# A change to a kernel

A Trainium2 kernel in raw Bass. Each change is traced through the code before it is run; then its result is given, and at the end why.

## The inputs

From the reference program:

~~~python
D_MODEL = 1024
BATCH = 1
SEQ = 512
DEPTH = 1
DEC_BATCH = 8
DEC_SEQ = 8
PAST_LEN = 1024
PAGE_SIZE = 128
HEAD_DIM = 64
MIX_WIDTH = D_MODEL
GROUP_WIDTH = MIX_WIDTH // 4
N_GROUP_HEADS = GROUP_WIDTH // HEAD_DIM
H_RWKV = N_GROUP_HEADS
H_FOX = N_GROUP_HEADS
H_MOBA = N_GROUP_HEADS
H_SB = N_GROUP_HEADS
H_ATT = H_FOX + H_MOBA + H_SB
RWKV_DECAY_RANK = 64
RWKV_A_RANK = 64
RWKV_GATE_RANK = 128
N_RWKV_COLS = 3 * GROUP_WIDTH + RWKV_DECAY_RANK + RWKV_A_RANK + RWKV_GATE_RANK
N_IN = N_RWKV_COLS + 3 * H_ATT * HEAD_DIM + H_FOX
D_FF = 4 * D_MODEL
MOBA_BLOCK = 256
MOBA_TOPK = 3
Q_BLOCK = 128
MOBA_Q_BLOCK = 64
RMS_EPS = 1e-6
RWKV_GN_EPS = 64e-5
RWKV_DECAY_OFFSET = 0.5
FORGET_BIAS = 3.0
POOL_NUM = 5
POOL_DEN = 4
kernel_name = 'hybrid_rwkv7_fox_moba_stickbreaking_step'
~~~

The reference program's inputs, by name, type and shape:

~~~text
x_prompt: float32 [1, 512, 1024]
x_sample: float32 [8, 8, 1024]
cache_kv: float32 [1, 80, 128, 2, 12, 64]
cache_logf: float32 [1, 80, 128, 4]
state_wkv: float32 [1, 8, 4, 64, 64]
state_shift: float32 [1, 8, 1024]
page_table: int32 [8, 8]
attn_norm: float32 [1, 1024]
w_in: float32 [1, 1024, 3332]
rwkv_mu: float32 [1, 1024]
rwkv_w0: float32 [1, 256]
rwkv_w_up: float32 [1, 64, 256]
rwkv_a0: float32 [1, 256]
rwkv_a_up: float32 [1, 64, 256]
rwkv_g_up: float32 [1, 128, 256]
rwkv_k_k: float32 [1, 256]
rwkv_k_a: float32 [1, 256]
rwkv_r_k: float32 [1, 4, 64]
rwkv_gn_w: float32 [1, 256]
rwkv_gn_b: float32 [1, 256]
q_norm: float32 [1, 8, 64]
k_norm: float32 [1, 8, 64]
b_forget: float32 [1, 4]
w_out: float32 [1, 1024, 1024]
mlp_norm: float32 [1, 1024]
w_mlp_up: float32 [1, 1024, 4096]
w_mlp_down: float32 [1, 4096, 1024]
~~~

## The kernel

This version passes the check below. Parts that the changes do not touch are left out, as marked.

~~~python
from contextlib import ExitStack
import numpy as np
import concourse.bass as bass
from concourse import mybir
F32 = mybir.dt.float32
I32 = mybir.dt.int32
F32R = mybir.dt.float32r
ALU = mybir.AluOpType
ACT = mybir.ActivationFunctionType
AX = mybir.AxisListType
D = 1024
SEQ, DB, DT = 512, 8, 8
NS = DB * DT
T = SEQ + NS
PAST, PAGE = 1024, 128
NPG = PAST // PAGE
HD = 64
H_ATT = 12
AW = H_ATT * HD
# ... lines 20 to 25 left out
NEG = -1e30
SP_MAX = 30.0
RMS_EPS = 1e-6
GN_EPS = 64e-5
DECAY = -float(np.exp(-0.5))
KEYS = PAST + NS
BLK = 256
NBLK = PAST // BLK
C_AN, C_MN, C_MU, C_W0, C_A0, C_KK, C_KA, C_RK, C_GW, C_GB, C_QN = 0, 8, 16, 24, 26, 28, 30, 32, 34, 36, 38
C_BM = 44
C_BF = 52
N_PRM = 56
K_ID, K_ONE, K_CAU, K_STR, K_ID64 = 0, 128, 256, 384, 512
# ... lines 39 to 46 stand in the diff
    p = np.arange(128)
    cst = np.zeros((128, N_CST), np.float32)
    cst[:, K_ID:K_ID + 128] = np.eye(128)
    cst[:, K_ONE:K_ONE + 128] = (p[:, None] // 64 == p[None, :] // 64)
    cst[:, K_CAU:K_CAU + 128] = np.where(p[None, :] <= p[:, None], 0, NEG)
    cst[:, K_STR:K_STR + 128] = np.where(p[None, :] < p[:, None], 0, NEG)
    q = p % 64
    t = np.arange(64)
    cst[:, K_ID64:K_ID64 + 64] = (q[:, None] == t[None, :])
    rc = np.zeros((128, N_RC), np.float32)
    same = q[:, None] // DT == t[None, :] // DT
    for at, keep in ((R_SU, q[:, None] < t[None, :]), (R_IU, q[:, None] <= t[None, :])):
        for c in range(NCH):
            rc[:, at + c * CH:at + (c + 1) * CH] = keep if c < NCH - 1 else keep & same
    def level(a, b, m):
        return (a // (2 * m) == b // (2 * m)) & (a // m % 2 == 1) & (b // m % 2 == 0)
    for n, m in enumerate((2, 4, 8, 16, 32)):
        rc[:, R_LEV + n * 64:R_LEV + (n + 1) * 64] = level(t[None, :], q[:, None], m)
    rc[:, R_L1:R_L1 + 64] = level(q[:, None], t[None, :], 1)
    rc[:, R_L1T:R_L1T + 64] = level(t[None, :], q[:, None], 1)
    for b in range(DB):
# ... lines 68 to 85 stand in the diff
def build(nc, d, o):
    ctx = ExitStack()
    with ctx:
        def sb(name, shape, dt=F32):
            return ctx.enter_context(nc.sbuf_tensor(name, shape, dt))
        def sem(name):
            return ctx.enter_context(nc.semaphore(name))
        cst = sb("cst", [128, N_CST])
        rc = sb("rc", [128, N_RC])
        prm = sb("prm", [128, N_PRM])
        NW = 3
        VQ = sb("VQ", [128, 7680])
# ... lines 98 to 100 left out
        with ExitStack() as before:
            W, HM, QK, AR = (before.enter_context(nc.sbuf_tensor(n, shape, F32)) for n, shape in (
# ... lines 103 to 114 left out
        PS = ctx.enter_context(nc.psum_tensor("PS", [128, 8 * 512], F32))
        ident = cst[:, K_ID:K_ID + 128]
        ones_head = cst[:, K_ONE:K_ONE + 128]
        hT = HM
        mixT = HM
        qT, kT = QK[:, 0:6, :], QK[:, 6:12, :]
        xin = VQ[:, 0:5 * D].rearrange("p (t c) -> p t c", t=5)
        V = VQ[:, 0:5 * AW].rearrange("p (t c) -> p t c", t=5)
# ... lines 123 to 131 left out
        ARf = AR[:, :, :].rearrange("p a c -> p (a c)")
# ... lines 133 to 151 left out
        nmax = small[:, 192:200]
        rsum = small[:, 200:208]
        rinv = small[:, 208:216]
        gate = small[:, 216:220]
        gsel = small[:, 220:224]
        gmin = small[:, 224:226]
        onec = small[:, 226:227]
        lfx = small[0:NS, 228:260]
        X4 = VQ[:, 5 * AW:]
        S0 = X4[:, 0:1024].rearrange("p (a b i) -> p a b i", a=2, b=DB)
# ... lines 162 to 174 stand in the diff
            nonlocal w0
            ap = Wf[:, w0:w0 + n]
            w0 += n
            return ap.rearrange(shape_str, **kw) if shape_str else ap
        cb = wpart(4 * SEQ, "p (h k) -> p h k", h=4)
        P4 = wpart(4 * 512, "p (r k) -> p r k", r=4)
        Pp = [P4[:, r, :] for r in range(4)] + [X4[:, 3136:3648]]
        PTp = wpart(2 * 512, "p (r k) -> p r k", r=2)
        Ya = wpart(2 * AW, "p (r k) -> p r k", r=2)
        T1p = wpart(2 * 512, "p (r k) -> p r k", r=2)
        T2p = wpart(520)
# ... lines 186 to 198 stand in the diff
        uf = X6[:, 2 * T:4 * T].rearrange("p (r t) -> p r t", r=2)
        in_const = sem("in_const")
        in_resid = sem("in_resid")
# ... lines 202 to 210 left out
        stored = sem("stored")
# ... lines 212 to 222 left out
        qkv_ev = sem("qkv_ev")
# ... lines 224 to 253 left out
        rw_done = sem("rw_done")
# ... lines 255 to 269 left out
        pv_ps = sem("pv_ps")
        pv_ev = sem("pv_ev")
        mt_ps = sem("mt_ps")
# ... lines 273 to 296 stand in the diff
        x2_std = sem("x2_std")
        x2s_ready = sem("x2s_ready")
        h2_ps = sem("h2_ps")
# ... lines 300 to 308 left out
        w_lo = sem("w_lo")
        y_ps = sem("y_ps")
        y_ready = sem("y_ready")
# ... lines 312 to 319 stand in the diff
        w_dn = d["w_mlp_down"][0].rearrange("(k p) c -> p k c", p=128)
        QC = 384
# ... lines 322 to 366 left out
        def page_at(eng, n):
            return bass.ds(eng.value_load(pt_sb[0:1, n:n + 1], min_val=0, max_val=d["cache_kv"].shape[1] - 1), 1)
# ... lines 369 to 377 left out
        UNITS = [(qt, h) for qt in range(4) for h in range(H_ATT)]
# ... lines 379 to 383 left out
        for n in range(len(STEPS)):
# ... lines 385 to 387 left out
            elif n >= R_AHEAD:
                done = (n - R_AHEAD + 1) * A_BESIDE // (len(STEPS) - R_AHEAD)
                ORDER += [("A", i) for i in range((n - R_AHEAD) * A_BESIDE // (len(STEPS) - R_AHEAD), done)]
# ... lines 391 to 396 stand in the diff
            for i, (t0, nr) in enumerate(TILES):
                sp.dma_start(xin[0:nr, i, :], xrows(i)).then_inc(in_x[i], 16)
            sp.dma_start(cst[:, :], d["cst"]).then_inc(in_const, 16)
            sp.dma_start(prm[:, :], d["prm"]).then_inc(in_const, 16)
            sp.dma_start(small[:, 128:192], d["shift0"]).then_inc(in_const, 16)
            sp.dma_start(pt_sb[:, :], d["page_table"].rearrange("(o b) n -> o (b n)", o=1)).then_inc(in_const, 16)
            sp.dma_start(rc[:, :], d["rc"]).then_inc(in_rc, 16)
            def load_w(n):
                if n >= NW:
                    sp.wait_ge(*used(n - NW))
                sp.dma_start(wview(n), pieces[n]).then_inc(in_w[n % NW], 16)
            def load_mlp(q):
                if q >= 2:
                    sp.wait_ge(w_hi, q - 1)
                    sp.wait_ge(w_lo, q - 1)
                sp.dma_start(mlp_view(Wraw, q), mlp[q]).then_inc(in_raw[q % 2], 16)
            for n in range(NW):
                load_w(n)
            sp.wait_ge(xT_ps, 5)
            sp.dma_start(lora[:, 0:256], d["lora_wa"]).then_inc(in_lora, 16)
            sp.dma_start(lora[:, 256:512], d["rwkv_g_up"][0]).then_inc(in_lora, 16)
            sp.dma_start(knorm, d["k_norm"].rearrange("l h d -> l (h d)").to_broadcast([128, 512])).then_inc(in_kn, 16)
            for n in range(NW, P_OUT):
                load_w(n)
            sp.wait_ge(qkv_ps, 30)
            sp.dma_start(Wf[:, w0 - N_PC:w0], d["pcst"]).then_inc(in_pc, 16)
            sp.wait_ge(tr_ps, 20)
            sp.wait_ge(k_out, 16 * 10)
            sp.dma_start(X4[:, 0:1024], d["s0"]).then_inc(in_s0, 16)
            sp.wait_ge(in_const, 16 * 4)
            for n in range(DB * NPG):
# ... lines 428 to 452 stand in the diff
            for q in range(2, NM):
                load_mlp(q)
            for i, (t0, nr) in enumerate(TILES):
                sp.wait_ge(y_ready, 16 + i)
                sp.dma_start(orows("y", i, 0, D), x2[0:nr, i, :]).then_inc(y_stored, 16)
            sp.wait_ge(y_stored, 16 * 5)
            sp.wait_ge(stored, 16 * (5 + 5 + 2))
            sp.wait_ge(k_out, 16 * 10)
            sp.wait_ge(shift_out, 16 * 2)
        @block.gpsimd
        def _(pool):
# ... lines 464 to 466 left out
            for g in (2, 3):
                pool.wait_ge(qk_normed, 5 * (g + 1))
                for i, (t0, nr) in enumerate(TILES):
                    c0 = (g - 2) * QC
                    pool.dma_start(orows("kv", i, c0, c0 + QC), ring[0:nr, g % 2, i, :]).then_inc(k_out, 16)
            pool.wait_ge(qkv_ev, 30)
            for i, (t0, nr) in enumerate(TILES):
                pool.dma_start(orows("kv", i, AW, 2 * AW), V[0:nr, i, :]).then_inc(stored, 16)
            pool.wait_ge(logf_ready, 1)
            for i, (t0, nr) in enumerate(TILES):
                pool.dma_start(orows("logf", i, 0, 4), logf[0:nr, 4 * i:4 * i + 4]).then_inc(stored, 16)
            pool.wait_ge(rw_done, 1)
# ... lines 479 to 489 stand in the diff
            pe.wait_ge(in_const, 16 * 4)
            for i, (t0, nr) in enumerate(TILES):
# ... lines 492 to 495 left out
                for k in range(KT):
                    last = turn(PS[:, base + k * 128:base + k * 128 + nr], xs[0:nr, i, k * 128:(k + 1) * 128],
                                ident[0:nr, 0:nr])
# ... lines 499 to 531 left out
            def head_sums(j0, slot_n):
                for a in range(2):
# ... lines 534 to 536 left out
                    src = slot(slot_n)[:, a, :]
# ... lines 538 to 549 left out
            for j in range(6):
                if j >= 2:
                    pe.wait_ge(lora_ev, j - 1)
                rows = (slice(0, 64), slice(64, 128), slice(0, 128))[j // 2]
# ... lines 554 to 589 left out
            def rwkv_products():
# ... lines 591 to 649 left out
                for a in range(2):
                    base = begin("Y", a, "U")
                    for c in range(NCH):
# ... lines 653 to 655 left out
                        if c == 8:
                            for h in (slice(0, 64), slice(64, 128)):
                                for b in range(DB):
                                    c0 = SEQ + b * DT
# ... lines 660 to 695 left out
            def scores(u):
                qt, h = UNITS[u]
                nk = (qt + 1) * 128
                if u >= 2:
                    pe.wait_ge(s_ev, u - 1)
                rows = slice(64 * (h % 2), 64 * (h % 2) + 64)
# ... lines 702 to 712 left out
            def times_v(u):
# ... lines 714 to 717 left out
                c0 = 7 * 512
# ... lines 719 to 722 left out
            def turn_y(qt):
                pe.wait_ge(pv_ev, min(12 * (qt + 1) + 1, NU))
                for n in range(2):
                    if 2 * qt + n:
                        pe.wait_ge(mt_ev, 2 * qt + n)
                    for j in range(3):
                        c0 = (3 * n + j) * 128
# ... lines 730 to 732 left out
            for what, i in ORDER:
                if what == "R":
                    next(rwkv)
                elif what == "L":
                    log_sums(i)
                elif what == "A":
# ... lines 739 to 744 left out
                        times_v(i - 7)
                    if i < NU:
# ... lines 747 to 831 stand in the diff
                for t, (t0, nr) in enumerate(TILES):
                    n = g * 5 + t
                    if n >= 8:
                        pe.wait_ge(o_ev, n - 7)
                    for k in range(KT):
                        last = mm(PS[0:nr, (n % 8) * 512:(n % 8 + 1) * 512], mixT[:, k, t0:t0 + nr],
# ... lines 838 to 900 left out
        def _(act):
            steps = [0]
            def link(ins):
                steps[0] += 1
                ins.then_inc(a_step, 1)
                act.wait_ge(a_step, steps[0])
# ... lines 907 to 916 left out
            def take(g):
                for t, (t0, nr) in enumerate(TILES):
# ... lines 919 to 921 left out
                    src = PS[0:nr, (n % 4) * 512:(n % 4) * 512 + QC]
# ... lines 923 to 944 left out
            for j in range(6):
                act.wait_ge(lora_ps, j + 1)
                dst = halves(slot((8, 9, 10)[j // 2])[:, j % 2, :])
# ... lines 948 to 969 left out
            def attend(i):
                u = i - 6
                if 0 <= u < NU:
                    nk = (UNITS[u][0] + 1) * 128
# ... lines 974 to 984 left out
                if 0 <= u < NU:
                    nk = (UNITS[u][0] + 1) * 128
                    bias = nmax[:, u % 8:u % 8 + 1]
                    x = Pp[u % NP_][:, 0:nk]
                    if is_sb(u):
                        n_sb[0] += 1
                        act.wait_ge(sb_in, n_sb[0])
                        f(x, x, ACT.Exp, bias=bias).then_inc(p_out, 1)
                    else:
                        act.wait_ge(a_in, u + 1)
                        f(x, x, ACT.Exp, bias=bias, accum_out=rsum[:, u % 8:u % 8 + 1]).then_inc(p_out, 1)
                u = i - 2
                if is_sb(u):
                    t1 = T1p[:, u % 2, 0:(UNITS[u][0] + 1) * 128]
                    act.wait_ge(a_in, u + 1)
                    link(f(t1, t1, ACT.Exp))
                    f(t1, t1, ACT.Ln, bias=1.0).then_inc(a_mid, 1)
            for what, i in ORDER:
                if what == "A":
                    attend(i)
                elif (what, i) == ("L", 2):
                    for h in range(4):
                        act.wait_ge(cb_ps, h + 1)
                        f(cb[:, h, :], PS[:, (4 + h) * 512:(5 + h) * 512], ACT.Copy).then_inc(cb_ready, 1)
                elif (what, i) == ("G", 0):
# ... lines 1010 to 1066 stand in the diff
                if q >= 2:
                    act.wait_ge(*mlp_used(q - 2))
                act.wait_ge(in_raw[q % 2], 16 * (q // 2 + 1))
                f(WH[:, q % 2, :], Wraw[:, q % 2, :], ACT.Copy).then_inc(w_hi, 1)
# ... lines 1071 to 1073 left out
            for i, (t0, nr) in enumerate(TILES):
                act.wait_ge(o_ev, 6 + i)
                f(xs[0:nr, i, :], x2[0:nr, i, :], ACT.Square, accum_out=ssq[0:nr, i:i + 1]).then_inc(x2_ssq, 1)
                act.wait_ge(x2_ssq, i + 1)
                f(rstd[:, i:i + 1], ssq[:, i:i + 1], ACT.Sqrt, scale=1.0 / D, bias=eps).then_inc(x2_std, 1)
            for i, (t0, nr) in enumerate(TILES):
                act.wait_ge(h2_f, i + 1)
                f(h2H[:, :, t0:t0 + nr], h2f[:, i % 2, :, 0:nr], ACT.Copy).then_inc(h2_hi, 1)
# ... lines 1082 to 1099 left out
        def _(dve):
            steps = [0]
            def link(ins):
                steps[0] += 1
                ins.then_inc(v_step, 1)
                dve.wait_ge(v_step, steps[0])
            tt, ts, stt = nc.vector.tensor_tensor, nc.vector.tensor_scalar, nc.vector.scalar_tensor_tensor
            copy, red, recip = nc.vector.tensor_copy, nc.vector.tensor_reduce, nc.vector.reciprocal
            MUL, ADD, SUB, MAX, MIN = ALU.mult, ALU.add, ALU.subtract, ALU.max, ALU.min
# ... lines 1109 to 1142 left out
            for m in range(8):
                ins = stt(xm[:, m, :], xm[:, m, :], col(C_MU + m), pT[:, m, :], MUL, ADD)
# ... lines 1145 to 1164 left out
            def norm_scale(g):
# ... lines 1166 to 1168 left out
                for t, (t0, nr) in enumerate(TILES):
                    x = ring[0:nr, g % 2, t, 0:nh * HD]
                    x3 = x.rearrange("p (h c) -> p h c", c=HD)
                    ins = tt(x3, x3, qrs[0:nr, t, 0:nh].unsqueeze(2).to_broadcast([nr, nh, HD]), MUL)
# ... lines 1173 to 1280 left out
            def rwkv_steps():
# ... lines 1282 to 1342 left out
                for c in range(1, 8):
# ... lines 1344 to 1346 left out
                    dst = chunked(5)[:, :, c + 1, :] if c < 7 else sfin
                    tt(dst, src, chunked(3)[:, :, c, :], ADD).then_inc(c_ev, 1)
                    yield
                for a in range(2):
                    src = take("U", a)
# ... lines 1352 to 1363 left out
                for a in range(2):
                    link(tt(S0[:, a], S0[:, a], pc[:, a, 8:16].unsqueeze(2).to_broadcast([128, DB, 64]), MUL))
                    src = take("SS", a)
# ... lines 1367 to 1393 left out
            def front(u):
                qt, h = UNITS[u]
                nk = (qt + 1) * 128
# ... lines 1397 to 1412 left out
            def mid(u):
                qt, h = UNITS[u]
                nk = (qt + 1) * 128
# ... lines 1416 to 1423 left out
            def take_out(u):
# ... lines 1425 to 1428 left out
                src = PS[:, 7 * 512:7 * 512 + 64]
                dst = Ya[:, qt % 2, h * HD:(h + 1) * HD]
# ... lines 1431 to 1434 left out
                else:
                    copy(dst, src).then_inc(pv_ev, 1)
            rwkv, norm = rwkv_steps(), rwkv_end()
            for what, i in ORDER:
                if what == "R":
                    next(rwkv)
                elif what == "L":
                    log_sums(i)
                elif what == "G" and i:
                    next(norm)
                elif what == "A":
# ... lines 1446 to 1448 left out
                        front(i - 1)
                    if 0 <= i - 7 < NU:
                        take_out(i - 7)
# ... lines 1452 to 1526 stand in the diff
                t0, nr = TILES[t]
                dve.wait_ge(o_ps, n + 1)
                x = x2[0:nr, t, g * 512:(g + 1) * 512]
                tt(x, x, PS[0:nr, (n % 8) * 512:(n % 8 + 1) * 512], ADD).then_inc(o_ev, 1)
# ... lines 1531 to 1575 left out
def kernel(**inputs):
# ... lines 1577 to 1579 left out
    cst, rc, sc, pcst = constants()
# ... lines 1581 to 1594 left out
    arrays.update(cst=cst, rc=rc, sc=sc, pcst=pcst, prm=prm)
# ... lines 1596 to 1613 left out
~~~

## The check

Each version is built for the chip and then run in the instruction-level simulator with its race detector on. The run must end, and the outputs must be finite and agree with the reference within bounds. A version can fail by a data race, a semaphore race, a deadlock, NaN or inf, wrong values, a read of memory that it has not written, or a refusal by the build. The simulator fills memory that was never written with NaN and refuses most reads of bytes that still belong to an earlier tile.

## Change 1, to the kernel above

~~~diff
--- before.py
+++ after.py
@@ -39,8 +39,9 @@
 N_CST = 576
 R_SU, R_IU, R_LEV, R_L1, R_L1T, R_BM = 0, 576, 1152, 1472, 1536, 1600
 N_RC = 2112
-S_MASK, S_HB, S_IOTA, S_QBD = 0, 512, 768, 772
+S_MASK, S_HB, S_IOTA, S_QBD = 0, 256, 512, 516
 N_SC = S_QBD
+NG_B = 4
 R_AHEAD, A_BESIDE = 12, 44
 N_PC = 512 + 64
 def constants():
@@ -68,18 +69,19 @@
         rc[:, R_BM + b * 64:R_BM + (b + 1) * 64] = (t // DT == b)
     sc = np.zeros((128, N_SC), np.float32)
     pcst = np.zeros((128, N_PC), np.float32)
-    r = p % DT
-    strict = (p // 32 == 2)
-    for b in range(DB):
-        own = t[None, :] // DT == b
-        s = t[None, :] % DT
-        ok = own & np.where(strict[:, None], s < r[:, None], s <= r[:, None])
-        sc[:, S_MASK + b * 64:S_MASK + (b + 1) * 64] = np.where(ok, 0, NEG)
+    r, owner = p % DT, p // 32
+    for g in range(2):
+        for strict in range(2):
+            seen = (t[None, :] % DT < r[:, None]) if strict else (t[None, :] % DT <= r[:, None])
+            ok = (t[None, :] // DT == 4 * g + owner[:, None]) & seen
+            c0 = S_MASK + (2 * g + strict) * 64
+            sc[:, c0:c0 + 64] = np.where(ok, 0, NEG)
+        for row in range(32):
+            sc[row, S_HB + g * 128:S_HB + (g + 1) * 128] = np.where((4 * g + owner == row // 4) & (p % 32 // DT == row % 4), -1, 0)
     for h in range(4):
         pcst[h, h * 128:(h + 1) * 128] = -1
     for b in range(DB):
         for h in range(4):
-            sc[4 * b + h, S_HB + 32 * b + 8 * h:S_HB + 32 * b + 8 * h + 8] = -1
             pcst[4 * b + h, 512:576] = (t // DT == b)
     sc[:, S_IOTA:S_IOTA + 4] = np.arange(1, 5)
     return cst, rc, sc, pcst
@@ -162,13 +164,13 @@
         hexp = X4[:, 1024:2048].rearrange("p (a b i) -> p a b i", a=2, b=DB)
         uexp = AR[:, 7, 0:1024].rearrange("p (a b i) -> p a b i", a=2, b=DB)
         sfin = X4[:, 3648:3776].rearrange("p (a i) -> p a i", a=2)
-        NKR = 4
+        NKR = 8
         Kr = ARf[:, 0:NKR * AW].rearrange("p (r c) -> p r c", r=NKR)
-        Vr = ARf[:, NKR * AW:(NKR + NPG) * AW].rearrange("p (r c) -> p r c", r=NPG)
-        at0 = (NKR + NPG) * AW
+        Vr = ARf[:, NKR * AW:2 * NKR * AW].rearrange("p (r c) -> p r c", r=NKR)
+        at0 = 2 * NKR * AW
         Call = X4[0:32, 2048:2048 + KEYS]
         cT = X4[0:4, 3136:3136 + SEQ]
-        qbd = rc[:, S_QBD:S_QBD + 384].rearrange("p (g c q) -> p g c q", g=2, c=6)
+        qbd = rc[:, S_QBD:S_QBD + 6 * DB * 32].rearrange("p (j b q) -> p j b q", j=6, b=DB)
         NP_ = 5
         w0 = 3 * 2 * T
         def wpart(n, shape_str=None, **kw):
@@ -186,13 +188,14 @@
         hot = wpart(512)
         own = wpart(NS)
         assert w0 <= NW * 4096
-        KTb = ARf[:, at0:at0 + 3072].rearrange("p (g c k) -> p g c k", g=2, c=6)
-        Z = ARf[0:96, at0 + 3072:at0 + 3072 + 2 * KEYS].rearrange("p (g k) -> p g k", g=2)
-        T1 = ARf[0:96, at0 + 5248:at0 + 5248 + KEYS]
-        T2 = ARf[0:96, at0 + 6336:at0 + 6336 + KEYS + 4]
-        PTs = ARf[:, at0 + 7500:at0 + 7500 + 9 * 96].rearrange("p (k r) -> p k r", k=9)
-        Ys = ARf[0:96, at0 + 8364:at0 + 8364 + 256]
-        assert at0 + 8364 + 256 <= 16 * 2 * T
+        Z = [[ARf[:, at0 + x * KEYS:at0 + (x + 1) * KEYS] for x in range(3)],
+             [VQ[:, 0:KEYS], VQ[:, KEYS:2 * KEYS], X4[:, 0:KEYS]]]
+        T1 = ARf[:, at0 + 3 * KEYS:at0 + 4 * KEYS]
+        T2 = ARf[:, at0 + 4 * KEYS:at0 + 5 * KEYS + 1]
+        assert at0 + 5 * KEYS + 1 <= 16 * 2 * T and 2 * KEYS <= 4 * AW
+        KTr = [QK[:, c, 0:512] for c in range(4)]
+        PTr = [QK[:, 4 + c, 0:3 * 128] for c in range(3)]
+        Ys = X4[:, KEYS:KEYS + AW]
         X6 = VQ[:, 5 * D:]
         h2f = X6[:, 0:2048].rearrange("p (r k t) -> p r k t", r=2, k=8)
         relu = X6[:, 0:2 * T].rearrange("p (r t) -> p r t", r=2)
@@ -273,24 +276,24 @@
         mt_ev = sem("mt_ev")
         kt_ps = sem("kt_ps")
         kt_ev = sem("kt_ev")
-        sg_ps = sem("sg_ps")
-        ss_ps = sem("ss_ps")
+        kt_used = sem("kt_used")
         qbd_ready = sem("qbd_ready")
         call_ready = sem("call_ready")
-        z_old = sem("z_old")
-        z_new = sem("z_new")
-        z_abs = sem("z_abs")
+        zh_ev = sem("zh_ev")
+        zn_ps = sem("zn_ps")
+        zn_ev = sem("zn_ev")
+        z_low = sem("z_low")
         z_ln = sem("z_ln")
         z_max = sem("z_max")
         z_sb = sem("z_sb")
         z_exp = sem("z_exp")
-        pn_ready = sem("pn_ready")
+        zr_ready = sem("zr_ready")
         spt_ps = sem("spt_ps")
         spt_ev = sem("spt_ev")
         spv_ps = sem("spv_ps")
-        spv_ev = sem("spv_ev")
         ys_ready = sem("ys_ready")
         yt_ps = sem("yt_ps")
+        yt_ev = sem("yt_ev")
         o_ps = sem("o_ps")
         o_ev = sem("o_ev")
         x2_ssq = sem("x2_ssq")
@@ -312,8 +315,8 @@
         in_x = [sem(f"in_x{i}") for i in range(5)]
         in_w = [sem(f"in_w{i}") for i in range(NW)]
         in_raw = [sem(f"in_raw{i}") for i in range(2)]
-        in_k = [sem(f"in_k{i}") for i in range(NKR)]
-        in_v = [sem(f"in_v{i}") for i in range(NPG)]
+        in_k = [sem(f"in_k{i}") for i in range(2)]
+        in_v = [sem(f"in_v{i}") for i in range(2)]
         w_in = d["w_in"][0].rearrange("(k p) c -> p k c", p=128)
         w_out = d["w_out"][0].rearrange("(k p) c -> p k c", p=128)
         w_up = d["w_mlp_up"][0].rearrange("(k p) c -> p k c", p=128)
@@ -391,6 +394,20 @@
         ORDER.append(("G", 0))
         for n in range(max(NG, NA - done)):
             ORDER += [("A", done + n)] * (done + n < NA) + [("G", n + 1)] * (n < NG)
+        NB_G = DB // NG_B
+        NU_K = NPG * 3
+        NJ = NPG + 1
+        D_ORDER = [("K", u) for u in range(NU_K)] + [("N", 0)]
+        for p in range(NPG):
+            D_ORDER += [("K", NU_K + 3 * p + x) for x in range(3)]
+            if p >= NPG // 2:
+                D_ORDER += [("V", 2 * (p - NPG // 2) + n) for n in range(2)]
+        D_ORDER += [("N", 1), ("V", NPG), ("V", NJ), ("F", 0)]
+        D_ORDER += [("V", NJ + 1 + j) for j in range(NJ + 1)] + [("F", 1)]
+        def unit_of(u):
+            s, x = divmod(u, 3)
+            g, p = divmod(s, NPG)
+            return s, g, p, x
         block = ctx.enter_context(nc.Block())
         @block.sync
         def _(sp):
@@ -428,25 +445,27 @@
                 b, p = divmod(n, NPG)
                 sp.dma_start(Call[4 * b:4 * b + 4, p * PAGE:(p + 1) * PAGE],
                              d["logf_t"][page_at(sp, n), :, :].rearrange("n h t -> (n h) t")).then_inc(in_lf, 16)
-            def load_k(n):
-                src = d["cache_kv"][0, page_at(sp, n), :, 0, :, :].rearrange("n t h c -> (n t) (h c)")
-                if n >= NKR:
-                    sp.wait_ge(kt_ps, 2 * (n - NKR + 1))
-                sp.dma_start(Kr[:, n % NKR, :], src).then_inc(in_k[n % NKR], 16)
+            def load_k(s):
+                g, p = divmod(s, NPG)
+                if s >= 2:
+                    sp.wait_ge(kt_ps, 6 * (s - 1))
+                for bb in range(NG_B):
+                    src = d["cache_kv"][0, page_at(sp, (NG_B * g + bb) * NPG + p), :, 0, :, :].rearrange("n t h c -> (n t) (h c)")
+                    sp.dma_start(Kr[:, (s % 2) * NG_B + bb, :], src).then_inc(in_k[s % 2], 16)
             sp.wait_ge(c_ps, AT["U", 1] + 1)
-            for n in range(NKR):
-                load_k(n)
+            load_k(0)
             sp.wait_ge(masked_ready, 2)
             sp.dma_start(rc[:, 0:N_SC], d["sc"]).then_inc(in_sc, 16)
-            for n in range(NKR, DB * NPG):
-                load_k(n)
-                if n == 2 * NPG:
+            sp.wait_ge(rw_done, 1)
+            for s in range(1, NB_G * NPG):
+                load_k(s)
+                if s == 12:
                     sp.wait_ge(mt_ps, 8)
                     for m in range(P_OUT, P_OUT + 2):
                         load_w(m)
                     for q in range(2):
                         load_mlp(q)
-            sp.wait_ge(spv_ps, DB)
+            sp.wait_ge(spv_ps, NB_G * NJ)
             sp.wait_ge(stored, 16 * 12)
             for i, (t0, nr) in enumerate(TILES):
                 sp.dma_start(x2[0:nr, i, :], xrows(i)).then_inc(in_resid, 16)
@@ -479,11 +498,13 @@
             pool.dma_start(o["wkv_prompt"], X4[:, 3648:3776]).then_inc(stored, 16)
             pool.dma_start(o["wkv_sample"], X4[:, 0:1024]).then_inc(stored, 16)
             pool.wait_ge(in_const, 16 * 4)
-            for n in range(DB * NPG):
-                src = d["cache_kv"][0, page_at(pool, n), :, 1, :, :].rearrange("n t h c -> (n t) (h c)")
-                if n >= NPG:
-                    pool.wait_ge(spv_ps, n // NPG)
-                pool.dma_start(Vr[:, n % NPG, :], src).then_inc(in_v[n % NPG], 16)
+            for s in range(NB_G * NPG):
+                g, p = divmod(s, NPG)
+                if s >= 2:
+                    pool.wait_ge(spv_ps, NJ * ((s - 2) // NPG) + (s - 2) % NPG + 1)
+                for bb in range(NG_B):
+                    src = d["cache_kv"][0, page_at(pool, (NG_B * g + bb) * NPG + p), :, 1, :, :].rearrange("n t h c -> (n t) (h c)")
+                    pool.dma_start(Vr[:, (s % 2) * NG_B + bb, :], src).then_inc(in_v[s % 2], 16)
         @block.tensor
         def _(pe):
             mm, turn = nc.tensor.matmul, nc.tensor.transpose
@@ -747,85 +768,99 @@
                         scores(i)
                     if 0 <= i - 5 < NU:
                         turn_p(i - 5)
-            def turn_pages(b, g):
-                for n in (b * NPG + 2 * g, b * NPG + 2 * g + 1):
-                    pe.wait_ge(in_k[n % NKR], 16 * (n // NKR + 1))
-                    for q in range(2):
-                        m = 2 * n + q
-                        if m >= 3:
-                            pe.wait_ge(kt_ev, m - 2)
-                        base = (3 + m % 3) * 512
-                        for c in range(3):
-                            last = turn(PS[:, base + c * 128:base + (c + 1) * 128],
-                                        Kr[:, n % NKR, (3 * q + c) * 128:(3 * q + c + 1) * 128], ident)
-                        last.then_inc(kt_ps, 1)
-            def sampled_scores(b):
-                turn_pages(b, 0)
-                if b >= 1:
-                    pe.wait_ge(z_old, b)
-                    pe.wait_ge(z_new, b)
-                if b >= 2:
-                    turn_result(b - 2)
-                pe.wait_ge(qbd_ready, b + 1)
-                for g in range(NPG // 2):
-                    if g + 1 < NPG // 2:
-                        turn_pages(b, g + 1)
-                    pe.wait_ge(kt_ev, 2 * (b * NPG + 2 * g + 2))
-                    n = b * NPG // 2 + g
+            def turn_keys(u):
+                s, g, p, x = unit_of(u)
+                if x == 0:
+                    pe.wait_ge(in_k[s % 2], 64 * (s // 2 + 1))
+                for m in (2 * u, 2 * u + 1):
+                    if m >= 2:
+                        pe.wait_ge(kt_ev, m - 1)
+                    for bb in range(NG_B):
+                        last = turn(PS[:, (m % 2) * 512 + bb * 128:(m % 2) * 512 + (bb + 1) * 128],
+                                    Kr[:, (s % 2) * NG_B + bb, (m % 6) * 128:(m % 6 + 1) * 128], ident)
+                    last.then_inc(kt_ps, 1)
+            def z_bank(x, c0, c1):
+                return PS[:, (3 + x) * 512 + c0:(3 + x) * 512 + c1]
+            def score_keys(u):
+                s, g, p, x = unit_of(u)
+                hn, pp = divmod(s, 4)
+                if pp == 0 and hn:
+                    pe.wait_ge(zh_ev, 3 * (hn - 1) + x + 1)
+                    if p == 0:
+                        pe.wait_ge(zn_ev, g)
+                if pp == 0 and x == 0:
+                    mm(z_bank(0, 0, 512), rc[0:32, S_HB + 128 * g:S_HB + 128 * (g + 1)], Call[:, p * PAGE:p * PAGE + 512],
+                       start=True, stop=False)
+                pe.wait_ge(kt_ev, 2 * u + 2)
+                for k in range(2):
+                    for bb in range(NG_B):
+                        last = mm(z_bank(x, pp * 128, (pp + 1) * 128)[32 * bb:32 * bb + 32], qbd[:, 2 * x + k, NG_B * g + bb, :],
+                                  KTr[(2 * u + k) % 4][:, bb * 128:(bb + 1) * 128],
+                                  start=(k == 0 and x > 0), stop=(k == 1 and (x > 0 or pp == 3)))
+                    last.then_inc(kt_used, 1)
+            def score_new(g):
+                for x in range(3):
+                    pe.wait_ge(zh_ev, 3 * (2 * g + 1) + x + 1)
+                    if x == 0:
+                        mm(z_bank(0, 0, NS), rc[0:32, S_HB + 128 * g:S_HB + 128 * (g + 1)], Call[:, PAST:KEYS],
+                           start=True, stop=False)
                     for k in range(2):
-                        for x in range(3):
-                            mm(PS[32 * x:32 * x + 32, g * 256:(g + 1) * 256], qbd[:, b % 2, 2 * x + k, :],
-                               KTb[:, n % 2, 2 * x + k, :], start=(k == 0), stop=(k == 1 and x > 0))
-                    if b == 0 and g == 0:
-                        pe.wait_ge(call_ready, 1)
-                    mm(PS[0:32, g * 256:(g + 1) * 256], rc[0:32, S_HB + 32 * b:S_HB + 32 * b + 32],
-                       Call[:, g * 256:(g + 1) * 256], start=False, stop=True).then_inc(sg_ps, 1)
-                for k in range(2):
-                    for x in range(3):
-                        mm(PS[32 * x:32 * x + 32, PAST:KEYS], qbd[:, b % 2, 2 * x + k, :],
-                           kT[:, 2 * x + k, SEQ:T], start=(k == 0), stop=(k == 1 and x > 0))
-                mm(PS[0:32, PAST:KEYS], rc[0:32, S_HB + 32 * b:S_HB + 32 * b + 32], Call[:, PAST:KEYS],
-                   start=False, stop=True).then_inc(ss_ps, 1)
-            def sampled_values(b):
-                pe.wait_ge(pn_ready, b + 1)
-                for jj in range(2):
-                    n = 2 * b + jj
-                    if n:
-                        pe.wait_ge(spt_ev, n)
-                    for j in range(5 * jj, min(5 * jj + 5, 9)):
-                        nk = min(128, KEYS - j * 128)
-                        base = 7 * 512 + (j % 5) * 96
-                        last = turn(PS[0:nk, base:base + 96], Z[:, b % 2, j * 128:j * 128 + nk], ident[0:96, 0:96])
-                    last.then_inc(spt_ps, 1)
-                pe.wait_ge(spt_ev, 2 * b + 2)
-                for p in range(NPG):
-                    pe.wait_ge(in_v[p], 16 * (b + 1))
-                if b >= 1:
-                    pe.wait_ge(spv_ev, 4 * b)
-                for j in range(NPG + 1):
-                    for x in range(3):
-                        v = (Vr[:, j, x * 256:(x + 1) * 256] if j < NPG
-                             else V[0:NS, 4, x * 256:(x + 1) * 256])
-                        p = PTs[:, j, 32 * x:32 * x + 32] if j < NPG else PTs[0:NS, 8, 32 * x:32 * x + 32]
-                        last = mm(PS[32 * x:32 * x + 32, 6 * 512:6 * 512 + 256], p, v, start=(j == 0), stop=(j == NPG))
+                        last = mm(z_bank(x, 0, NS), qbd[:, 2 * x + k, NG_B * g:NG_B * (g + 1), :], kT[:, 2 * x + k, SEQ:T],
+                                  start=(k == 0 and x > 0), stop=(k == 1))
+                last.then_inc(zn_ps, 1)
+            def turn_probs(g, j):
+                n = NJ * g + j
+                nk = min(128, KEYS - j * 128)
+                if j == 0:
+                    pe.wait_ge(z_exp, 3 * (g + 1))
+                if n:
+                    pe.wait_ge(spt_ev, n)
+                for x in range(3):
+                    last = turn(PS[0:nk, 2 * 512 + x * 128:2 * 512 + (x + 1) * 128], Z[g][x][:, j * 128:j * 128 + nk], ident)
+                last.then_inc(spt_ps, 1)
+            def times_values(g, j):
+                n = NJ * g + j
+                nk = min(128, KEYS - j * 128)
+                s = NPG * g + j
+                pe.wait_ge(spt_ev, n + 1)
+                if j < NPG:
+                    pe.wait_ge(in_v[s % 2], 64 * (s // 2 + 1))
+                if g and j == 0:
+                    pe.wait_ge(yt_ev, 4 * g)
+                for x in range(3):
+                    for bb in range(NG_B):
+                        rows = slice(32 * bb, 32 * bb + 32)
+                        v = Vr[:, (s % 2) * NG_B + bb, x * 256:(x + 1) * 256] if j < NPG else V[0:NS, 4, x * 256:(x + 1) * 256]
+                        last = mm(PS[rows, 6 * 512 + x * 256:6 * 512 + (x + 1) * 256],
+                                  PTr[n % 3][0:nk, x * 128 + 32 * bb:x * 128 + 32 * bb + 32], v,
+                                  start=(j == 0 and x != 1), stop=(j == NPG), skip_group_check=True)
                 last.then_inc(spv_ps, 1)
-            def turn_result(b):
-                pe.wait_ge(ys_ready, b + 1)
-                for k in range(2):
-                    last = turn(PS[:, 6 * 512 + 256 + 96 * k:6 * 512 + 352 + 96 * k], Ys[:, k * 128:(k + 1) * 128],
-                                ident[0:96, 0:96])
+            def turn_result(g):
+                pe.wait_ge(ys_ready, 3 * g + 3)
+                for i in range(6):
+                    last = turn(PS[:, 6 * 512 + i * 128:6 * 512 + (i + 1) * 128], Ys[:, i * 128:(i + 1) * 128], ident)
                 last.then_inc(yt_ps, 1)
             pe.wait_ge(mt_ev, 8)
             pe.wait_ge(in_sc, 16)
-            for b in range(DB + 1):
-                if b < DB:
-                    sampled_scores(b)
+            pe.wait_ge(qbd_ready, 1)
+            pe.wait_ge(call_ready, 1)
+            for what, i in D_ORDER:
+                if what == "K":
+                    turn_keys(i)
+                    if i % NU_K:
+                        score_keys(i - 1)
+                elif what == "N":
+                    score_keys(NU_K * (i + 1) - 1)
+                    score_new(i)
+                elif what == "V":
+                    g, j = divmod(i, NJ + 1)
+                    if j < NJ:
+                        turn_probs(g, j)
+                    if j:
+                        times_values(g, j - 1)
                 else:
-                    turn_result(DB - 2)
-                if b >= 1:
-                    sampled_values(b - 1)
-            turn_result(DB - 1)
-            pe.wait_ge(spv_ev, 4 * DB)
+                    turn_result(i)
+            pe.wait_ge(yt_ev, 4 * NB_G)
             pe.wait_ge(rw_done, 1)
             for g in range(2):
                 w_wait(pe, P_OUT + g)
@@ -1010,57 +1045,57 @@
                     act.wait_ge(c_ev, len(STEPS))
                     f(slot(3), slot(3), ACT.Sqrt, bias=gneps).then_inc(gnstd_ready, 1)
                     nc.scalar.preload_act_table_set("natural_log_exp_and_others")
-            def take_pages(b, pages):
-                if b >= DB:
-                    return
-                for p in pages:
-                    n = b * NPG + p
-                    g = n // 2
-                    if g >= 2 and p % 2 == 0:
-                        act.wait_ge(sg_ps, g - 1)
-                    for q in range(2):
-                        m = 2 * n + q
-                        act.wait_ge(kt_ps, m + 1)
-                        base = (3 + m % 3) * 512
-                        f(KTb[:, g % 2, 3 * q:3 * q + 3, (p % 2) * 128:(p % 2 + 1) * 128],
-                          PS[:, base:base + 384].rearrange("p (c k) -> p c k", c=3), ACT.Copy).then_inc(kt_ev, 1)
-            def scale_result(b):
-                act.wait_ge(spv_ps, b + 1)
-                if b >= 1:
-                    act.wait_ge(yt_ps, b)
-                f(Ys, PS[0:96, 6 * 512:6 * 512 + 256], ACT.Copy, scale=rinv[0:96, b % 2:b % 2 + 1]).then_inc(ys_ready, 1)
-            def take_values(b):
-                act.wait_ge(yt_ps, b + 1)
-                c0 = SEQ + b * DT
+            def take_keys(u):
+                for m in (2 * u, 2 * u + 1):
+                    act.wait_ge(kt_ps, m + 1)
+                    if m >= 4:
+                        act.wait_ge(kt_used, m - 3)
+                    f(KTr[m % 4], PS[:, (m % 2) * 512:(m % 2 + 1) * 512], ACT.Copy).then_inc(kt_ev, 1)
+            def softplus(g):
+                act.wait_ge(z_low, g + 1)
+                link(f(T1, T1, ACT.Exp))
+                f(T1, T1, ACT.Ln, bias=1.0).then_inc(z_ln, 1)
+            def soft_exp(g, x):
+                act.wait_ge(z_max, 2 * g + x + 1)
+                f(Z[g][x], Z[g][x], ACT.Exp, bias=nmax[:, 3 * g + x:3 * g + x + 1],
+                  accum_out=rsum[:, 2 * g + x:2 * g + x + 1]).then_inc(z_exp, 1)
+            def stick_exp(g):
+                act.wait_ge(z_sb, g + 1)
+                f(Z[g][2], T1, ACT.Exp, bias=nmax[:, 3 * g + 2:3 * g + 3]).then_inc(z_exp, 1)
+            def take_result(g):
+                act.wait_ge(spv_ps, NJ * (g + 1))
+                act.wait_ge(zr_ready, g + 1)
+                for x in range(3):
+                    src = PS[:, 6 * 512 + x * 256:6 * 512 + (x + 1) * 256]
+                    scale = rinv[:, 2 * g + x:2 * g + x + 1] if x < 2 else 1.0
+                    f(Ys[:, x * 256:(x + 1) * 256], src, ACT.Copy, scale=scale).then_inc(ys_ready, 1)
+                act.wait_ge(yt_ps, g + 1)
+                c0 = SEQ + g * NG_B * DT
+                src = PS[:, 6 * 512:6 * 512 + 6 * 128].rearrange("p (x k b h q) -> p x k b h q", x=3, k=2, b=NG_B, h=4)
                 for k in range(2):
-                    src = PS[:, 6 * 512 + 256 + 96 * k:6 * 512 + 352 + 96 * k].rearrange("p (x h q) -> p x h q", x=3, h=4)
                     for hf in range(2):
                         rows = slice(64 * hf, 64 * hf + 64)
-                        f(mixT[rows, 2 + k:8:2, c0:c0 + DT], src[rows, :, 2 * k + hf, :], ACT.Copy).then_inc(spv_ev, 1)
-            take_pages(0, range(NPG))
-            for b in range(DB):
-                z = Z[:, b % 2, :]
-                act.wait_ge(ss_ps, b + 1)
-                if b >= 2:
-                    act.wait_ge(spt_ps, 2 * (b - 1))
-                f(z[:, 0:PAST], PS[0:96, 0:PAST], ACT.Copy).then_inc(z_old, 1)
-                act.wait_ge(z_abs, b + 1)
-                link(f(T1[64:96, :], T1[64:96, :], ACT.Exp))
-                f(T1[64:96, :], T1[64:96, :], ACT.Ln, bias=1.0).then_inc(z_ln, 1)
-                if b >= 1:
-                    scale_result(b - 1)
-                take_pages(b + 1, range(0, 2))
-                if b >= 1:
-                    take_values(b - 1)
-                take_pages(b + 1, range(2, 4))
-                act.wait_ge(z_max, b + 1)
-                f(z[0:64], z[0:64], ACT.Exp, bias=nmax[0:64, 0:1], accum_out=rsum[0:64, 0:1]).then_inc(z_exp, 1)
-                take_pages(b + 1, range(4, 6))
-                act.wait_ge(z_sb, b + 1)
-                f(z[64:96], T1[64:96, :], ACT.Exp, bias=nmax[64:96, 0:1]).then_inc(z_exp, 1)
-                take_pages(b + 1, range(6, NPG))
-            scale_result(DB - 1)
-            take_values(DB - 1)
+                        dst = mixT[rows, 2 + k:8:2, c0:c0 + NG_B * DT].rearrange("p x (b q) -> p x b q", b=NG_B)
+                        f(dst, src[rows, :, k, :, 2 * k + hf, :], ACT.Copy).then_inc(yt_ev, 1)
+            for what, i in D_ORDER:
+                if what == "K":
+                    take_keys(i)
+                    if i == NU_K + 1:
+                        softplus(0)
+                    elif i == NU_K + 4:
+                        soft_exp(0, 0)
+                    elif i == NU_K + 7:
+                        soft_exp(0, 1)
+                    elif i == NU_K + 11:
+                        stick_exp(0)
+                elif (what, i) == ("N", 1):
+                    softplus(1)
+                    soft_exp(1, 0)
+                elif what == "F":
+                    take_result(i)
+                    if i == 0:
+                        soft_exp(1, 1)
+                        stick_exp(1)
             def split_hi(q):
                 if q >= NM:
                     return
@@ -1452,75 +1487,73 @@
             dve.wait_ge(mt_ps, 8)
             link(nc.vector.memset(qbd[:, :, :, :], 0.0))
             link(nc.vector.memset(T2[:, 0:1], 0.0))
-            link(nc.vector.memset(rinv[64:96, 0:2], 1.0))
+            for k in range(2):
+                for hf in range(2):
+                    rows = slice(64 * hf, 64 * hf + 64)
+                    q0 = 16 * k + 8 * hf
+                    ins = copy(qbd[rows, k:6:2, :, q0:q0 + 8],
+                               qT[rows, k:6:2, SEQ:T].rearrange("p j (b q) -> p j b q", b=DB))
+                    if (k, hf) != (1, 1):
+                        link(ins)
+            ins.then_inc(qbd_ready, 1)
             dve.wait_ge(in_lf, 16 * DB * NPG)
             dve.wait_ge(in_sc, 16)
             nc.vector.tensor_tensor_scan(Call, onec[0:32].to_broadcast([32, KEYS]), Call, 0.0, MUL, ADD).then_inc(call_ready, 1)
-            def spread_q(b):
-                if b >= 2:
-                    dve.wait_ge(ss_ps, b - 1)
-                c0 = SEQ + b * DT
-                for k in range(2):
-                    for hf in range(2):
-                        rows = slice(64 * hf, 64 * hf + 64)
-                        q0 = 16 * k + 8 * hf
-                        ins = copy(qbd[rows, b % 2, k:6:2, q0:q0 + 8], qT[rows, k:6:2, c0:c0 + DT])
-                        if (k, hf) != (1, 1):
-                            link(ins)
-                ins.then_inc(qbd_ready, 1)
-            def take_new(b):
-                dve.wait_ge(ss_ps, b + 1)
-                if b >= 2:
-                    dve.wait_ge(spt_ps, 2 * (b - 1))
-                tt(Z[:, b % 2, PAST:KEYS], PS[0:96, PAST:KEYS], rc[0:96, S_MASK + 64 * b:S_MASK + 64 * b + 64],
-                   ADD).then_inc(z_new, 1)
-            def sampled_softmax(b):
-                z = Z[:, b % 2, :]
-                dve.wait_ge(z_old, b + 1)
-                dve.wait_ge(z_new, b + 1)
-                if b:
-                    dve.wait_ge(z_exp, 2 * b)
-                ts(T1[64:96, :], z[64:96], SP_MAX, None, MIN).then_inc(z_abs, 1)
-                m = slice(32, 64)
-                old = z[m, 0:PAST].rearrange("p (n k) -> p n k", n=NBLK)
-                link(red(gate[m], old, AX.X, ADD))
-                link(red(gmin[m, 0:1], gate[m], AX.X, MIN))
-                link(ts(gsel[m], gate[m], gmin[m, 0:1], None, ALU.is_equal))
-                link(tt(gsel[m], gsel[m], rc[m, S_IOTA:S_IOTA + NBLK], MUL))
-                link(red(gmin[m, 1:2], gsel[m], AX.X, MAX))
-                link(ts(gsel[m], gsel[m], gmin[m, 1:2], NEG, ALU.is_equal, MUL))
-                link(tt(old, old, gsel[m].unsqueeze(2).to_broadcast([32, NBLK, BLK]), ADD))
-                red(nmax[0:64, 0:1], z[0:64], AX.X, MAX, negate=True).then_inc(z_max, 1)
-                dve.wait_ge(z_ln, b + 1)
-                s = slice(64, 96)
-                link(tt(T1[s], z[s], T1[s], MAX))
-                link(nc.vector.tensor_tensor_scan(T2[s, 1:KEYS + 1], onec[s].to_broadcast([32, KEYS]), T1[s], 0.0, MUL, ADD))
-                link(tt(T1[s], z[s], T2[s, 0:KEYS], ADD))
-                ts(nmax[s, 0:1], T2[s, KEYS:KEYS + 1], -1.0, None, MUL).then_inc(z_sb, 1)
-                dve.wait_ge(z_exp, 2 * b + 2)
-                if b >= 2:
-                    dve.wait_ge(ys_ready, b - 1)
-                recip(rinv[0:64, b % 2:b % 2 + 1], rsum[0:64, 0:1]).then_inc(pn_ready, 1)
-            def take_turned_p(b):
-                for jj in range(2):
-                    dve.wait_ge(spt_ps, 2 * b + jj + 1)
-                    if b and jj == 0:
-                        dve.wait_ge(spv_ps, b)
-                    if jj == 0:
-                        copy(PTs[:, 0:5, :], PS[:, 7 * 512:7 * 512 + 480].rearrange("p (j r) -> p j r", j=5)).then_inc(spt_ev, 1)
-                    else:
-                        link(copy(PTs[:, 5:8, :], PS[:, 7 * 512:7 * 512 + 288].rearrange("p (j r) -> p j r", j=3)))
-                        copy(PTs[0:NS, 8, :], PS[0:NS, 7 * 512 + 288:7 * 512 + 384]).then_inc(spt_ev, 1)
-            spread_q(0)
-            for b in range(DB + 1):
-                if b + 1 < DB:
-                    spread_q(b + 1)
-                if b < DB:
-                    take_new(b)
-                if b >= 1:
-                    take_turned_p(b - 1)
-                if b < DB:
-                    sampled_softmax(b)
+            def take_scores(u):
+                s, g, p, x = unit_of(u)
+                dve.wait_ge(kt_used, 2 * u + 2)
+                copy(Z[g][x][:, (p - 3) * 128:(p + 1) * 128], PS[:, (3 + x) * 512:(4 + x) * 512]).then_inc(zh_ev, 1)
+            def take_new(g):
+                dve.wait_ge(zn_ps, g + 1)
+                for x in range(3):
+                    c0 = S_MASK + (2 * g + (x == 2)) * 64
+                    ins = tt(Z[g][x][:, PAST:KEYS], PS[:, (3 + x) * 512:(3 + x) * 512 + NS], rc[:, c0:c0 + NS], ADD)
+                    if x < 2:
+                        link(ins)
+                ins.then_inc(zn_ev, 1)
+            def sampled_softmax(g):
+                zf, zm, zs = Z[g]
+                dve.wait_ge(zh_ev, 6 * (g + 1))
+                dve.wait_ge(zn_ev, g + 1)
+                if g:
+                    dve.wait_ge(z_exp, 3 * g)
+                ts(T1, zs, SP_MAX, None, MIN).then_inc(z_low, 1)
+                red(nmax[:, 3 * g:3 * g + 1], zf, AX.X, MAX, negate=True).then_inc(z_max, 1)
+                old = zm[:, 0:PAST].rearrange("p (n k) -> p n k", n=NBLK)
+                link(red(gate, old, AX.X, ADD))
+                link(red(gmin[:, 0:1], gate, AX.X, MIN))
+                link(ts(gsel, gate, gmin[:, 0:1], None, ALU.is_equal))
+                link(tt(gsel, gsel, rc[:, S_IOTA:S_IOTA + NBLK], MUL))
+                link(red(gmin[:, 1:2], gsel, AX.X, MAX))
+                link(ts(gsel, gsel, gmin[:, 1:2], NEG, ALU.is_equal, MUL))
+                link(tt(old, old, gsel.unsqueeze(2).to_broadcast([128, NBLK, BLK]), ADD))
+                red(nmax[:, 3 * g + 1:3 * g + 2], zm, AX.X, MAX, negate=True).then_inc(z_max, 1)
+                dve.wait_ge(z_ln, g + 1)
+                link(tt(T1, zs, T1, MAX))
+                link(nc.vector.tensor_tensor_scan(T2[:, 1:KEYS + 1], onec.to_broadcast([128, KEYS]), T1, 0.0, MUL, ADD))
+                link(tt(T1, zs, T2[:, 0:KEYS], ADD))
+                ts(nmax[:, 3 * g + 2:3 * g + 3], T2[:, KEYS:KEYS + 1], -1.0, None, MUL).then_inc(z_sb, 1)
+                dve.wait_ge(z_exp, 3 * g + 2)
+                recip(rinv[:, 2 * g:2 * g + 2], rsum[:, 2 * g:2 * g + 2]).then_inc(zr_ready, 1)
+            def take_turned_p(g, j):
+                n = NJ * g + j
+                nk = min(128, KEYS - j * 128)
+                dve.wait_ge(spt_ps, n + 1)
+                if n >= 3:
+                    dve.wait_ge(spv_ps, n - 2)
+                copy(PTr[n % 3][0:nk, :], PS[0:nk, 2 * 512:2 * 512 + 3 * 128]).then_inc(spt_ev, 1)
+            for what, i in D_ORDER:
+                if what == "K":
+                    if i % NU_K and unit_of(i - 1)[2] % 4 == 3:
+                        take_scores(i - 1)
+                elif what == "N":
+                    take_scores(NU_K * (i + 1) - 1)
+                    take_new(i)
+                    sampled_softmax(i)
+                elif what == "V":
+                    g, j = divmod(i, NJ + 1)
+                    if j < NJ:
+                        take_turned_p(g, j)
             dve.wait_ge(in_resid, 16 * 5)
             for n in range(10):
                 g, t = divmod(n, 5)
~~~

### Trace

1. The diff, hunk by hunk.
- Constants: `S_HB` 256, `S_IOTA` 512, `S_QBD` 516, `NG_B = 4`. New masks and a 32x128 forget selector per group of four sequences.
- Buffers: `Kr` and `Vr` have 8 slots each, in two halves. `qbd` is 1536 wide. `Z` has two groups of three 128-row arrays, with `Z[1]` in `VQ` and `X4`. `KTr` and `PTr` lie in `QK`, `Ys` in `X4`.
- Semaphores: `kt_used`, `zh_ev`, `zn_ps`, `zn_ev`, `z_low`, `zr_ready` and `yt_ev` replace older ones. `in_k` and `in_v` are pairs.
- `D_ORDER` fixes a common order of K, N, V and F items for PE, ACT and DVE.
- SP and Pool: loads go by step s, four DMAs each.
- PE: keys use banks 0 and 1, scores 3 to 5, turned probabilities 2, values 6 and 7.
- ACT and DVE: new loops over `D_ORDER`.

2. Space. `at0 = 2*8*768 = 12288`. `Z[0]` ends at 15552, `T1` at 16640 and `T2` at 17729, below 16*1152 = 18432. `qbd` ends at 516 + 1536 = 2052, inside 2112. `Z[1][0:2]` ends at 2176 in `VQ`, below tile 4 of `V`, which starts at 3072. `KTr` and `PTr` use columns below 512 of `QK`, so the sampled columns 512 to 575 of `qT` and `kT` remain. Space closes.

3. Layout. A score row is 32*bb + 8*head + query. `S_HB` selects row 4b+h with `4*g + owner == row // 4` and `p % 32 // DT == row % 4`, which agrees. `qbd` puts heads 2k and 2k+1 of each mixer in chunk 2x+k at `q0 = 16*k + 8*hf`, which agrees too. The mask index is `2*g + (x == 2)`, strict for the stick-breaking heads.

4. K ring. Step s gives six `kt_ps`. `load_k(2)` waits for 6, `load_k(12)` for 66 and `load_k(15)` for 84, each the end of step s-2. The PE waits `in_k[s % 2]` at 64*(s//2+1): 64 for s=0 and s=1, 512 for s=15. Four DMAs of 16 make 64, so only the full count passes. `turn_keys` reuses bank m%2 after `kt_ev` m-1, and `take_keys` reuses `KTr[m % 4]` after `kt_used` m-3. This closes.

5. V ring. Step s waits for `spv_ps`: 1 at s=2, 8 at s=9, 10 at s=10. `times_values(g, j)` brings the count to 9g+j+1, so step s-2 is finished each time.

6. Accumulation flags. For x=0 one matmul with start covers 128 rows and 512 columns, and later products add. For x>0 each 128-column piece has its own start. The Trainium skill's PSUM page says a start clears bits, not data, over the bank and the quadrants written, so finished pieces remain. In `times_values`, x=0 clears bank 6 in every quadrant and x=1 then overwrites where bits are clear, while x=2 starts in bank 7. The values come out right. Outputs at partition 96 are a new column position; the skill's TensorE page lists 96 as a legal start. What the group check says of the pieces of bank 3 is not printed.

7. Is `Z[1]` free when DVE first writes it? `take_scores(33)`, for s=11, copies into `VQ[:, 0:1088]`, and u=35 writes `X4[:, 0:1088]`. Pool stored `V` and `X4[:, 0:1024]` with `.then_inc(stored, 16)`. The printed wait `sp.wait_ge(stored, 16 * 12)` comes only after `sp.wait_ge(spv_ps, NB_G * NJ)`. DVE's writes wait only on `kt_used`. In the printed lines no semaphore says those stores have finished reading. This is a possible data race; lines left out before the phase might hold a wait, though the `X4` stores are issued only after `rw_done`.

8. Group 0 softmax: does it proceed? DVE at ("N", 0) raises `z_low`, then `z_max` twice, and waits `z_ln` 1. ACT runs `softplus(0)` after `take_keys(25)`, then `soft_exp(0, 0)` at 28 and `soft_exp(0, 1)` at 31, giving `z_exp` 2. PE can reach unit 31: `score_keys(24)` needs `zh_ev` 4 and `zn_ev` 1, both already raised by DVE. DVE passes `dve.wait_ge(z_exp, 3 * g + 2)` at 2. At 35 `stick_exp(0)` makes it 3. Group 0 closes.

9. The V items of group 0. The loop adds V 0,1 at p=4; 2,3 at p=5; 4,5 at p=6; and 6,7 at p=7. Then comes `[("N", 1), ("V", NPG), ("V", NJ), ("F", 0)]`, that is N 1, V 8, V 9, F 0. Before N 1, DVE has done `take_turned_p(0, 0)` to `(0, 7)`, so `spt_ev` is 8. PE has done `times_values(0, 0)` to `(0, 6)`, so `spv_ps` is 7.

10. Can group 1's softmax finish at N 1? DVE takes the scores and new keys, passes `z_exp` 3, raises `z_low` to 2 and `z_max` to 3 and then 4. ACT's N 1 runs `softplus(1)` and `soft_exp(1, 0)`, so `z_ln` is 2 and `z_exp` is 4. DVE continues through `z_sb` and meets `dve.wait_ge(z_exp, 3 * g + 2)`, which is 5 for g=1.

11. Who gives the fifth `z_exp`? On ACT it is `soft_exp(1, 1)`, placed under `F` after `take_result(i)`. `take_result(0)` begins with `act.wait_ge(spv_ps, NJ * (g + 1))`, which is 9. PE reaches 8 at V 8 with `times_values(0, 7)`. The ninth is `times_values(0, 8)` at V 9 (divmod(9, 10) = (0, 9)), which waits `spt_ev` 9.

12. Who gives the ninth `spt_ev`? `take_turned_p(0, 8)` does, at V 8 on DVE, which stands after N 1 in `D_ORDER`. DVE is still inside `sampled_softmax(1)`. Does any other line raise `z_exp`, `spv_ps` or `spt_ev`? The old incrementing blocks are removed, and the new ones are only those quoted. The cycle is DVE waits `z_exp` 5, ACT waits `spv_ps` 9, PE waits `spt_ev` 9, DVE. Each engine executes its own waits in program order, so no timing opens it.

13. Remaining places. `take_result` orders the Ys writes, transposes and evictions through `ys_ready`, `yt_ps` and `yt_ev` 4 per group. `PTr[n % 3]` is reused after `spv_ps` n-2. SP ends up behind `spv_ps` 18, which is never reached.

14. Weighing. The unordered reuse of `VQ` and `X4` in step 7 is met earlier in program order, but it depends on the stores' completion and on how the detector orders them. The cycle of steps 10 to 12 is certain on every schedule: 4 is the highest `z_exp` that can be reached while 5 is needed. The forecast is that the run stops in the second group's softmax with DVE, ACT and PE waiting on one another.

Verdict before the run: it deadlocks (chance of passing: 3 in 100).

### Result

The version failed with a data race.

~~~text
RaceCondition: Single-core race (core 0)
WRITE(VQ) without proper synchronization with prior op READ(VQ) that updates stored to 16, but this WRITE only waited on stored >= 0. The prior op is SDMA packets on SWDGE queue 0 (qPoolDynamic) engines 0,1,2,3,4,5,6,7,8,9,10,11,12,13,14,15 (#12 on engine 0).
Prior Instruction I-2031 :  PL DMACopy wait:S[qkv_ev]>=30 out=[dt.float32@out_kv_prompt_set+768:[[1536, 128], [1, 768]]] in=[dt.float32@VQ_set:[[7680, 128], [1, 768]]] queue=qPoolDynamic mode=Copy oob_is_err=True cce_op=AluOpType.bypass single_packet=False ant_dge_precooked=False  update:S[stored]+=16
Current Instruction I-12080 : DVE TensorCopy wait:S[kt_used]>=68 out=[dt.float32@VQ_set:[[7680, 128], [1, 512]]] in=[dt.float32@PS_set+1536:[[4096, 128], [1, 512]]]  update:S[zh_ev]++1
~~~

## Trying a fix

Step 7 found it: Pool's I-2031 raises `stored` to 16, while DVE's I-12080 waits only `kt_used` 68. DVE needs all 12 stores, 192, before `Z[1]`. Steps 10 to 12 hold; ACT's exponentials move to N 1. `x2` likely overlaps late `Ys`, so SP waits `yt_ps`.

~~~diff
--- before.py
+++ after.py
@@ -467,4 +467,5 @@
                         load_mlp(q)
             sp.wait_ge(spv_ps, NB_G * NJ)
+            sp.wait_ge(yt_ps, NB_G)
             sp.wait_ge(stored, 16 * 12)
             for i, (t0, nr) in enumerate(TILES):
@@ -1092,9 +1093,8 @@
                     softplus(1)
                     soft_exp(1, 0)
+                    soft_exp(1, 1)
+                    stick_exp(1)
                 elif what == "F":
                     take_result(i)
-                    if i == 0:
-                        soft_exp(1, 1)
-                        stick_exp(1)
             def split_hi(q):
                 if q >= NM:
@@ -1502,4 +1502,6 @@
             def take_scores(u):
                 s, g, p, x = unit_of(u)
+                if g:
+                    dve.wait_ge(stored, 16 * 12)
                 dve.wait_ge(kt_used, 2 * u + 2)
                 copy(Z[g][x][:, (p - 3) * 128:(p + 1) * 128], PS[:, (3 + x) * 512:(4 + x) * 512]).then_inc(zh_ev, 1)
~~~

The count 192 covers every V, logf and state store, and those depend on nothing from group 1. At N 1 ACT now raises `z_exp` to 6 before `take_result(0)`, needing only `z_max` 4 and `z_sb` 2, so DVE passes 5 and reaches V 8. SP's wait for two `yt_ps` protects the last `Ys` read and closes no cycle. The risk left is in reuse of `VQ` or weight buffers by left-out lines. Chance of passing: 77 in 100.

The patched version passed the check.

The run confirms that the patched version ends with no race reported and with right values; it was not run on a chip. The `stored` wait cures the race, and the moved exponentials open the printed cycle. `take_result(0)` now follows them. The `yt_ps` wait rests on a guess about left-out lines. No run tested a hunk alone.

## Why change 1 failed

The rule that decides: a semaphore that starts a store does not order its end, and here `qkv_ev` orders only the start of the `V` stores. The Trainium skill's DMA page gives the full completion increment as the ordering available. In the old kernel `Z` lay in `ARf`, and the printed `x2` load stood behind `sp.wait_ge(stored, 16 * 12)`. A chip is exposed too (not run): the stores are issued earlier, but no printed wait puts their end before the new writes.

The trace in hindsight. Step 7 found the very pair but called it only "a possible data race" and allowed for a wait in lines left out. Step 14 then ranked the cycle above it because the race "depends on the stores' completion". A detector that asks for a chain of waits does not need the accesses to overlap in time. Step 7 also gave the copies too wide a range: `take_scores(33)` writes only columns 0 to 511 of `VQ`, and u=35 only columns 0 to 511 of `X4`. Both still overlap bytes that the stores read.

The order was also readable: u=33 is taken at the K item 34, before `("N", 1)`, where DVE would block at `z_exp` 5. The race is therefore met first.

The cycle of steps 10 to 12 holds in the printed code, but the failing run stopped before it. The patched version moved `soft_exp(1, 1)` and `stick_exp(1)` to `("N", 1)`, ahead of `take_result(0)`, and ended its run. The counts in steps 4, 5 and 8 recount correctly.

To carry over. When scratch is moved onto a buffer that earlier DMAs store from, find a wait on those stores' full completion before the first new write, either on the writing engine or in a chain of waits that leads to it. If a deadlock is also found, compare program positions, since an unordered write that stands ahead of the blocked wait on the same engine, and can be reached, is reported first.
